# A change to a kernel

A Trainium2 kernel in raw Bass. Each change is traced through the code before it is run; then its result is given, and at the end why.

## The inputs

From the reference program:

~~~python
D_MODEL = 1024
BATCH = 1
SEQ = 256
DEPTH = 1
CTX_LEN = 256
GRID_W = 64
GLA_HEADS = 4
GLA_DK = 128
GLA_DV = 256
GLA_RANK = 16
GLA_TAU = 16.0
GLA_CHUNK = 64
GLA_QK = GLA_HEADS * GLA_DK
GLA_V = GLA_HEADS * GLA_DV
RET_HEADS = 4
RET_DK = 128
RET_DV = 256
RET_CHUNK = 128
RET_QK = RET_HEADS * RET_DK
RET_V = RET_HEADS * RET_DV
ROPE_BASE = 10000.0
N_GROUPS = 4
EXPERTS_PER_GROUP = 8
N_EXPERTS = N_GROUPS * EXPERTS_PER_GROUP
TOP_K = 2
EXPERT_FF = 256
MOE_BLOCK = 128
NORM_EPS = 1e-6
IN_SPLITS = (GLA_QK, GLA_QK, GLA_V, GLA_V, GLA_RANK, GLA_RANK,
             RET_QK, RET_QK, RET_V, RET_V, D_MODEL, D_MODEL)
IN_WIDTH = sum(IN_SPLITS)
HEAD_DIM = 64
ROPE_THETA = 10000.0
EPS = 1e-6
ATTN_SCALE = HEAD_DIM ** -0.5
Q_BLOCK = 128
DSA_HEADS = 8
DSA_Q_RANK = 256
DSA_KV_RANK = 128
IDX_HEADS = 8
IDX_DIM = 64
IDX_SCALE = IDX_HEADS ** -0.5 * IDX_DIM ** -0.5
DSA_TOPK_MAX = 256
NSA_HEADS = 8
NSA_KV_HEADS = 2
NSA_GROUP = NSA_HEADS // NSA_KV_HEADS
CMP_BLOCK = 32
def setup_inputs(seed=0):
    out = dict(first_inputs(seed))
    for name, value in second_inputs(seed + 1).items():
        if name != "x":
            out[name + "_2"] = value
    return out
def setup_inputs(seed=0):
    import zlib
    import numpy as np
    out = dict(_drawn_inputs(seed))
    spreads = {}
    factors = {'b_router_group': 8.0,
     'b_router_expert': 2.759,
     'norm1_g_2': 2.772,
     'dsa_cq_g_2': 3.261,
     'dsa_ckv_g_2': 8.0,
     'idx_k_ln_g_2': 3.867,
     'idx_k_ln_b_2': 4.706,
     'dsa_qn_g_2': 8.0,
     'dsa_kn_g_2': 8.0,
     'nsa_cmp_pe_2': 8.0,
     'nsa_qn_g_2': 8.0,
     'nsa_kn_g_2': 8.0,
     'norm2_g_2': 8.0,
     'mem_norm_g_2': 8.0,
     'xq_norm_g_2': 8.0,
     'xk_norm_g_2': 8.0,
     'norm3_g_2': 9.602}
    for name, (base, spread) in spreads.items():
        noise = np.random.default_rng([zlib.crc32(name.encode()), seed]).standard_normal(out[name].shape)
        drawn = base * np.exp(spread * noise) if base else spread * noise
        out[name] = __import__('jax').numpy.asarray(drawn.astype(out[name].dtype))
    for name, factor in factors.items():
        out[name] = (out[name] * factor).astype(out[name].dtype)
    return out
~~~

## The kernel

This version passes the check below. Parts that the changes do not touch are left out, as marked.

~~~python
import numpy as np
import concourse.bass as bass
from concourse import mybir
from contextlib import ExitStack
F32 = mybir.dt.float32
U32 = mybir.dt.uint32
ALU = mybir.AluOpType
ACT = mybir.ActivationFunctionType
AX = mybir.AxisListType
P = 128
L = 256
NT = L // P
D = 1024
KD = D // P
# ... lines 15 to 17 left out
EPS = 1e-6
GROUPS, PER_GROUP = 4, 8
EXPERTS, FF = 32, 256
PAIRS = EXPERTS // 2
CAP = 64
CT = CAP // NT
QUADS = PAIRS // 2
# ... lines 25 to 36 left out
RING = 6
# ... lines 38 to 115 left out
def plan():
# ... lines 117 to 159 left out
    sums.extend(["rt", "rank"])
    moe_at, moe_sums = len(freed), len(sums)
    for i in range(1, PAIRS, 2):
# ... lines 163 to 190 left out
SUMS, FREED, MOE_AT, MOE_SUMS = plan()
NO = {name: n for n, name in enumerate(SUMS)}
X_AT = NO["xkT1"] + 1
RAW = {"xk": (0, 0, 0), "rt": (4, 2, 2), "pj": (8, 5, 7), "xq": (12, 7, 9), "ff": (16, 11, 13)}
ADA_AT = len(FREED) + MOE_RING
def program(nc, stream, cdram, coldram, rowdram, biasdram, x, ctxt, cvec, wlr_d, wr_d, mem, wukv_d, out):
# ... lines 197 to 200 left out
    with st:
        def sb(name, shape):
            return st.enter_context(nc.sbuf_tensor(name, shape, F32))
        def sem(name):
            return st.enter_context(nc.semaphore(name))
        ring = sb("ring", [P, RING, TW])
# ... lines 207 to 214 left out
        rM = sb("rM", [P, 2])
# ... lines 216 to 218 left out
        ss = sb("ss", [P, 4])
        ms = sb("ms", [P, 4])
        rt = sb("rt", [P, 4])
        rs = sb("rs", [P, 4])
# ... lines 223 to 240 left out
        sp = sb("sp", [P, NT, 4])
# ... lines 242 to 262 left out
        QK, V, ST, FA, LC, LL, CX, SC, GT = 0, 4096, 8192, 12288, 14336, 16384, 18432, 24576, 25600
        xr = region(FA, 4, D)
        junk = region(ST, D)
        junk0 = region(QK + 512, D)
# ... lines 267 to 288 left out
        g1bc, g2bc = region(V, D), region(V + 1024, D)
# ... lines 290 to 292 left out
        hlat = region(ST + 2048, NT, D)
        xn2 = region(QK, NT, D)
# ... lines 295 to 301 left out
        ysb = region(LC + 2560, D)
# ... lines 303 to 312 left out
        memx = region(QK + 2048, NT, D)
# ... lines 314 to 321 left out
        R = region(17920, NT, 36, HD)
# ... lines 323 to 348 left out
        OA = region(0, NT, D)
        oT2 = region(2048, KD, L)
        xn3 = region(4608, NT, D)
        hT3 = region(FA, KD, L)
        qx, qxT = region(22528, NT, 512), region(23552, XH, L)
        xP = [region(24576, 512), region(25088, 512)]
        xPT = [region(25600, 512), region(26112, 512)]
        qsq = region(2048, NT * XH, XD)
        ox = region(0, NT, 512)
        oxT = region(1024, XH, L)
        ffh = region(LC, 32, L)
        bank = [st.enter_context(nc.psum_tensor(f"bank{k}", [P, 512], F32)) for k in range(8)]
        X, Y = bank[4], bank[5]
        O = [bank[6], bank[7]]
        acc = bank[4:8]
        tile_loaded = [sem(f"tile_loaded{k}") for k in range(RING)]
        tables_in, consts_in, x_in, out_done = sem("tables_in"), sem("consts_in"), sem("x_in"), sem("out_done")
        cv_in, cols_in, small_in = sem("cv_in"), sem("cols_in"), sem("small_in")
        rows_in, reload_in, bias_in, nfin_in = sem("rows_in"), sem("reload_in"), sem("bias_in"), sem("nfin_in")
        sum_ready, sum_taken = sem("sum_ready"), sem("sum_taken")
# ... lines 369 to 375 stand in the diff
        la_ready, ctxk_ready = sem("la_ready"), sem("ctxk_ready")
        factors, scores, scores_taken, values, values_taken = (
            sem("factors"), sem("scores"), sem("scores_taken"), sem("values"), sem("values_taken"))
        head_var, head_root, og_ready = sem("head_var"), sem("head_root"), sem("og_ready")
        gbc_ready, mod2_ready, y_done, res_done = sem("gbc_ready"), sem("mod2_ready"), sem("y_done"), sem("res_done")
        rt_sub, rt_exp, rt_dv, rt_ev = sem("rt_sub"), sem("rt_exp"), sem("rt_dv"), sem("rt_ev")
        oh_ready, over_ready, xn_ready, r0_ready = sem("oh_ready"), sem("over_ready"), sem("xn_ready"), sem("r0_ready")
        class Round:
            def __init__(self, tag):
                self.g_done, self.u_done = sem(tag + "gates_done"), sem(tag + "ups_done")
                self.xg_ready, self.xg_taken = sem(tag + "gathered"), sem(tag + "gathered_taken")
                self.t_ready, self.t_taken = sem(tag + "turned"), sem(tag + "turned_taken")
                self.y_ready, self.y_taken = sem(tag + "downs_done"), sem(tag + "downs_taken")
                self.p_ready, self.pw_ready = sem(tag + "places"), sem(tag + "weighted")
                self.sil_ready, self.hid_ready = sem(tag + "silus"), sem(tag + "hidden")
                self.added = sem(tag + "added")
        main, more = Round("moe_"), Round("more_")
        main.ahead, more.ahead = 0, 2
        moved = sem("moved")
        spare_loaded = [sem(f"spare_loaded{k}") for k in range(RING)]
        more_loaded = [sem(f"more_loaded{k}") for k in range(RING)]
        more_spare = [sem(f"more_spare{k}") for k in range(RING)]
# ... lines 398 to 413 left out
        act_step, dve_step = sem("act_step"), sem("dve_step")
        block = st.enter_context(nc.Block())
        @block.sync
        def _(sp):
            def load(t):
                if t >= RING:
                    kind, n = FREED[t - RING]
                    sp.wait_ge({"sum": sum_ready, "xv": xv_ready, "g": main.g_done, "u": main.u_done,
                                "y": main.y_ready, "ffo": ffo_done}[kind], n)
                at = t if t < MOE_AT + MOE_RING else t + MOE_RING
                sp.dma_start(ring[:, t % RING, :], stream[at]).then_inc(tile_loaded[t % RING], 16)
            def load_spare(s):
                sp.dma_start(spare[s], stream[MOE_AT + s]).then_inc(spare_loaded[s], 16)
            sp.dma_start(memx, mem.rearrange("b (i p) d -> p (b i) d", p=P)).then_inc(mem_in, 16)
            def load_ada(h):
                for g in range(4):
                    sp.dma_start(ada1[4 * h + g], stream[ADA_AT + 4 * h + g]).then_inc(ada_in[h], 16)
            branches = MOE_AT - 12
# ... lines 432 to 437 stand in the diff
                if t == branches + 1:
                    sp.wait_ge(sum_ready, NO["m7"] + 1)
                    load_spare(0)
                if t == branches + 5:
                    sp.wait_ge(sum_ready, NO["ot7"] + 1)
                    load_spare(1)
                    sp.wait_ge(values_taken, 8)
                    load_spare(2)
            sp.wait_ge(y_done, 8)
            for s in range(3, RING):
                load_spare(s)
            for s in range(RING):
                kind, n = FREED[MOE_AT + s - RING]
                assert kind == "sum"
                sp.wait_ge(sum_ready, n)
                p = (MOE_AT + s) % RING
                sp.dma_start(ring[:, p, :], stream[MOE_AT + RING + s]).then_inc(tile_loaded[p], 16)
            with sp.Fori(1, QUADS) as q:
                for h in range(2):
                    for s in range(RING):
                        if s < 4:
                            sp.wait_ge((main.g_done, main.u_done)[s // 2], q * 2 + (h - 1))
                        else:
                            sp.wait_ge(main.y_ready, q * 4 + (2 * h - 2))
                        p = (MOE_AT + s) % RING
                        dst, landed = ((spare[s], spare_loaded[s]), (ring[:, p, :], tile_loaded[p]))[h]
                        sp.dma_start(dst, stream[q * (2 * RING) + (MOE_AT + RING * h + s)]).then_inc(landed, 16)
            sp.wait_ge(over_ready, 1)
            over = sp.value_load(over_i[0:1, 0:1], min_val=0, max_val=1)
            with sp.If(over > 0):
                sp.wait_ge(main.y_ready, 2 * PAIRS)
                with sp.Fori(0, L // CAP - 1) as r:
                    with sp.Fori(0, QUADS) as q:
                        for h in range(2):
                            for s in range(RING):
                                if s < 4:
                                    sp.wait_ge((more.g_done, more.u_done)[s // 2], r * PAIRS + (q * 2 + (h + 1)))
                                else:
                                    sp.wait_ge(more.y_ready, r * (2 * PAIRS) + (q * 4 + (2 * h + 2)))
                                p = (MOE_AT + s) % RING
                                dst, landed = ((spare[s], more_spare[s]), (ring[:, p, :], more_loaded[p]))[h]
                                sp.dma_start(dst, stream[q * (2 * RING) + (MOE_AT + RING * h + s)]).then_inc(landed, 16)
                sp.wait_ge(more.y_ready, 2 * PAIRS * (L // CAP - 1) + 4)
            for t in range(MOE_AT + MOE_RING, len(FREED)):
                load(t)
            for i in range(NT):
                sp.wait_ge(x_final, 2 * i + 2)
                sp.dma_start(out[0, P * i:P * i + P, :], hlat[:, i, :]).then_inc(out_done, 16)
            sp.wait_ge(out_done, 16 * NT)
        @block.gpsimd
        def _(pool):
# ... lines 489 to 500 left out
            for i in range(NT):
                pool.wait_ge(squares, 18 + i + 1)
                pool.tensor_scalar(hlat[:, i, :], hlat[:, i, :], rA[:, i:i + 1], None, ALU.mult).then_inc(x2_ready, 1)
            pool.wait_ge(sum_taken, NO["qi1"] + 1)
            turns = Count()
            for i in range(NT):
                src, dst = R[:, i, 16:24, :], R2[:, i, 16:24, :]
                cb = C("cos2")[:, 32 * i:32 * i + 32].unsqueeze(1).broadcast_to([P, H2, 32])
                sb_ = C("sin2")[:, 32 * i:32 * i + 32].unsqueeze(1).broadcast_to([P, H2, 32])
                x1, x2 = src[:, :, 0:32], src[:, :, 32:64]
                for half, (u, v, op) in enumerate(((x1, x2, ALU.subtract), (x2, x1, ALU.add))):
                    pool.tensor_tensor(pt1, u, cb, ALU.mult).then_inc(pool_step, 1)
                    turns.one()
                    pool.tensor_tensor(pt2, v, sb_, ALU.mult).then_inc(pool_step, 1)
                    pool.wait_ge(pool_step, turns.one())
                    pool.tensor_tensor(dst[:, :, 32 * half:32 * half + 32], pt1, pt2, op).then_inc(pool_step, 1)
                    pool.wait_ge(pool_step, turns.one())
            pool.memset(pool_mark[:, :], 0.0).then_inc(idx_q_ready, 1)
        @block.scalar
        def _(act):
            step = Count()
# ... lines 522 to 529 stand in the diff
            taken = Count()
            def take(name):
                assert NO[name] == taken.n, (name, SUMS[taken.n])
                act.wait_ge(sum_ready, NO[name] + 1)
                return bank[NO[name] % NB]
            def copy(name, dst, func=ACT.Copy, scale=1.0, two=256):
                b = take(name)
                act.activation(dst, b[:, :].rearrange("p (a b) -> p a b", b=two), func, scale=scale).then_inc(sum_taken, 1)
                taken.one()
            def turn_scaled(name, dst, k, gain):
                b = take(name)
                for n in range(2):
                    act.activation(dst[:, 2 * k + n, :], b[:, 256 * n:256 * n + 256], ACT.Copy,
                                   scale=col(gain, 2 * k + n)).then_inc((act_step, sum_taken)[n], 1)
                step.one()
                taken.one()
            act.wait_ge(cv_in, 16)
# ... lines 547 to 550 left out
            loads = Count()
            act.wait_ge(tables_in, 16)
            def preload(func):
                n = loads.one() - 1
                act.activation(warm[:, n:n + 1], ones[:, 0:1], func)
            def row_squares(src, n, junk=junk):
                for i in range(n):
                    act.activation(junk, src[:, i, :], ACT.Square, accum_out=ss[:, i:i + 1]).then_inc(squares, 1)
                    act.wait_ge(squares, sq.one())
            preload(ACT.Sqrt)
            act.wait_ge(cols_in, 16)
            for k in (0, 2):
                act.wait_ge(raw_ready, k + 1)
                for n in range(2):
                    ins = act.activation(mT2[:, 2 * k + n, :], bank[4 + k][:, 256 * n:256 * n + 256], ACT.Copy,
                                         scale=col("mem_norm", 2 * k + n))
                ins.then_inc(raw_act, 1)
# ... lines 568 to 583 stand in the diff
            act.activation(ada_rows[:, 0:256], bank[4][:, 0:256], ACT.Copy).then_inc(rows_ready, 1)
# ... lines 585 to 590 stand in the diff
            act.wait_ge(ada_ready, 2)
            act.activation(ada_rows[:, 256:512], bank[5][:, 0:256], ACT.Copy).then_inc(rows_ready, 1)
            act.dma_start(consts[:, 7 * P:], cdram[:, 7 * P:]).then_inc(consts_in, 16)
            act.wait_ge(mod_ready, 2)
            for k in range(0, KD, 2):
                act.wait_ge(x_ready, k + 1)
                for c, h in ((1, hc), (0, hl)):
                    ins = act.activation(h[:, k, :], bank[(X_AT + k) % NB][:, 256 * (1 - c):256 * (1 - c) + 256], ACT.Identity,
                                         bias=mod1[:, 2 * k + c:2 * k + c + 1],
                                         scale=mod1[:, 16 + 2 * k + c:16 + 2 * k + c + 1])
                ins.then_inc(x_act, 1)
            act.wait_ge(xv_ready, 1)
            for i in range(NT):
                ins = act.activation(vx[:, i, TC:2 * TC], bank[7][:, 256 * i:256 * i + 256], ACT.Copy, scale=rM[:, i:i + 1])
            b = take("lr")
            act.activation(lrT[0:64, 0:256], b[0:64, 0:256], ACT.Copy).then_inc(sum_taken, 1)
# ... lines 607 to 649 left out
            def decays(h):
                b = take(f"fac{h}")
                B = b[:, :].rearrange("p (d t) -> p d t", d=2)
# ... lines 653 to 664 left out
                for d in range(2):
# ... lines 666 to 678 left out
                    last = act.activation(f[:, d, 896:1024], B[:, d, near:near + 128], ACT.Exp,
                                          scale=1.0 / TAU, bias=m[:, 1, d, 2:3])
                    if d == 0:
                        last.then_inc(act_step, 1)
                        step.one()
                    else:
                        last.then_inc(sum_taken, 1)
# ... lines 686 to 708 left out
            preload(ACT.Sqrt)
            act.wait_ge(head_var, 1)
            act.activation(hr[:, :], hv[:, :], ACT.Sqrt).then_inc(head_root, 1)
# ... lines 712 to 752 left out
            preload(ACT.Sqrt)
# ... lines 754 to 756 left out
            def piece_squares(src, junk, accum):
                act.activation(junk, src, ACT.Square, accum_out=accum).then_inc(squares, 1)
                act.wait_ge(squares, sq.one())
            def residual_squares(k):
                act.wait_ge(res_done, k + 1)
                for i in range(NT):
                    piece_squares(hlat[:, i, 256 * k:256 * k + 256], region(QK + 1024 + 256 * i, 256), sp[:, i, k:k + 1])
# ... lines 764 to 766 left out
            raw_turned("rt", 0, h2T, mod2[:, 8:9])
            residual_squares(2)
            raw_turned("rt", 1, h2T, mod2[:, 10:11])
            raw_turned("rt", 2, h2T, mod2[:, 12:13])
            residual_squares(3)
            act.wait_ge(means, 3)
            act.activation(rt[:, 0:2], ms[:, 0:2], ACT.Sqrt).then_inc(roots, 1)
# ... lines 774 to 784 left out
            def experts(R, r):
                def gathered(q, fill, n):
                    act.wait_ge(R.xg_ready, n)
                    b = bank[1 + fill % 2]
                    for m in range(2):
                        k = 2 * fill + m
                        ins = act.activation(xgs[q][:, k, :].rearrange("p (e j c) -> p j e c", e=4, j=NT),
                                             b[:, 256 * m:256 * m + 256].rearrange("p (j e c) -> p j e c", e=4, j=NT),
                                             ACT.Identity, bias=mod2[:, k:k + 1], scale=mod2[:, 8 + k:9 + k])
                        if m == 1:
                            ins.then_inc(R.xg_taken, 1)
                fills = 2 * PAIRS + 4
                for f in range(4):
                    gathered(0, f, r * fills + (f + 1))
                with act.Fori(0, QUADS // 2) as i:
                    for n in range(4):
                        q, h = divmod(n, 2)
                        act.wait_ge(R.u_done, r * PAIRS + (i * 4 + (n + 1 + R.ahead)))
                        act.wait_ge(R.hid_ready, r * (PAIRS + 1) + (i * 4 + (n + 1)))
                        act.activation(sil, bank[0][:, 0:FF], ACT.Silu).then_inc(R.sil_ready, 1)
                        gathered(1 - q, 2 * h, r * fills + (i * 8 + (2 * n + 5)))
                        act.wait_ge(R.t_ready, r * PAIRS + (i * 4 + (n + 1)))
                        act.activation(hT_PT, bank[3][:, 0:384], ACT.Copy).then_inc(R.t_taken, 1)
                        gathered(1 - q, 2 * h + 1, r * fills + (i * 8 + (2 * n + 6)))
            preload(ACT.Silu)
            experts(main, 0)
            act.wait_ge(over_ready, 1)
            over = act.value_load(over_i[0:1, 0:1], min_val=0, max_val=1)
            with act.If(over > 0):
                with act.Fori(0, L // CAP - 1) as r:
                    experts(more, r)
                act.wait_ge(more.added, L // CAP)
            preload(ACT.Sqrt)
# ... lines 818 to 824 left out
            act.wait_ge(main.added, 1)
# ... lines 826 to 834 left out
            for n in range(4):
                piece_squares(acc[n][:, :], junk[:, 0:512], sp[:, n // 2, n % 2:n % 2 + 1])
            act.wait_ge(means, 4)
            act.activation(rt[:, 0:2], ms[:, 0:2], ACT.Sqrt).then_inc(roots, 1)
            for i in range(NT):
                act.wait_ge(t_ready, i + 1)
                piece_squares(hlat[:, i, :], junk, ss[:, i:i + 1])
            act.wait_ge(means, 5)
            act.activation(rt[:, 0:2], ms[:, 0:2], ACT.Sqrt).then_inc(roots, 1)
# ... lines 844 to 849 left out
            act.activation(hrt[:, 42:48], hms[:, 42:48], ACT.Sqrt).then_inc(head_rt, 1)
# ... lines 851 to 862 left out
            act.activation(hrt[:, 0:16], hms[:, 0:16], ACT.Sqrt).then_inc(head_rt, 1)
# ... lines 864 to 874 left out
            act.activation(hrt[:, 16:32], hms[:, 16:32], ACT.Sqrt).then_inc(act_step, 1)
            step.one()
            act.activation(hrt[:, 40:42], hms[:, 40:42], ACT.Sqrt).then_inc(head_rt, 1)
# ... lines 878 to 880 left out
            act.activation(hrt[:, 32:40], hms[:, 32:40], ACT.Sqrt).then_inc(head_rt, 1)
            act.wait_ge(sum_taken, taken.n)
            act.activation(gates, p2[:, :, 1736:1760].rearrange("p i (h c) -> p i h c", c=3), ACT.Sigmoid).then_inc(gates_ready, 1)
            preload(ACT.Sqrt)
# ... lines 885 to 892 left out
            act.activation(hrt[0:NCMP, 48:50], hms[0:NCMP, 48:50], ACT.Sqrt).then_inc(head_rt, 1)
# ... lines 894 to 944 left out
            preload(ACT.Sqrt)
# ... lines 946 to 948 left out
            def chunk_squares(k):
                act.wait_ge(sum_taken, NO[f"ao{k}"] + 1)
                for i in range(NT):
                    piece_squares(hlat[:, i, 256 * k:256 * k + 256], tm[1][:, 256 * i:256 * i + 256], sp[:, i, k:k + 1])
# ... lines 953 to 960 left out
            act.wait_ge(means, 6)
            act.activation(rt[:, 0:2], ms[:, 0:2], ACT.Sqrt).then_inc(roots, 1)
# ... lines 963 to 966 left out
            act.activation(hrt[:, 0:8], hms[:, 0:8], ACT.Sqrt).then_inc(head_rt, 1)
# ... lines 968 to 989 left out
            preload(ACT.Sqrt)
# ... lines 991 to 993 left out
            def half_squares(n):
                act.wait_ge(sum_taken, NO[f"xp{n // 2}{n % 2}"] + 1)
                piece_squares(hlat[:, n % 2, 512 * (n // 2):512 * (n // 2) + 512], tm[n % 2], sp[:, n % 2, n // 2:n // 2 + 1])
# ... lines 997 to 1004 left out
            act.wait_ge(means, 7)
            act.activation(rt[:, 0:2], ms[:, 0:2], ACT.Sqrt).then_inc(roots, 1)
# ... lines 1007 to 1010 left out
        def _(pe):
            t = Count()
            done = Count()
            def tile():
                n = t.n
                pe.wait_ge(tile_loaded[n % RING], 16 * (n // RING + 1))
                t.one()
                return ring[:, n % RING, :].rearrange("p (k n) -> p k n", k=KD)
# ... lines 1019 to 1100 left out
            def turn_x(k):
                if k >= NB:
                    pe.wait_ge((x_act, x_dve)[k % 2], (k - NB) // 2 + 1)
                for i in range(4):
                    mm = pe.transpose(bank[(X_AT + k) % NB][:, 128 * i:128 * i + 128], xr[:, i, 128 * k:128 * k + 128], ident)
# ... lines 1106 to 1113 left out
            pe.wait_ge(normed, 4)
# ... lines 1115 to 1137 left out
            pe.wait_ge(own_in, 16)
# ... lines 1139 to 1202 left out
            for i in range(8):
# ... lines 1204 to 1208 left out
                if i < HEADS:
                    F = f.rearrange("p (d s) -> p d s", d=2)
# ... lines 1211 to 1280 left out
            for j in range(4):
                token_rows(f"wo{j}", tile(), yT)
                if j >= 1:
                    pe.wait_ge(res_done, j)
                    if j == 3:
                        raw_turned("rt", 0)
                    turn_raw(j - 1, bank[4 + 2 * ((j - 1) % 2)], bank[5 + 2 * ((j - 1) % 2)])
            b = fresh("rt")
            for c in range(4):
# ... lines 1290 to 1292 left out
                if c < 3:
                    raw_turned("rt", c)
                else:
                    pe.wait_ge(raw_dve, RAW["rt"][2] + 5)
# ... lines 1297 to 1310 left out
            assert t.n == MOE_AT and done.n == MOE_SUMS
            pe.wait_ge(sum_taken, MOE_SUMS - 1)
            def experts(R, r, ring_sem, spare_sem, base):
# ... lines 1314 to 1321 left out
                def scatter():
                    for n in range(2):
                        for j in range(NT):
                            own = slice(2 * CT * j, 2 * CT * j + 2 * CT)
                            mm = pe.matmul(acc[2 * j + n][:, :], hT_PT[own, 256:384], ysb[own, 512 * n:512 * n + 512],
                                           start=False, stop=False, skip_group_check=True)
                    return mm
                fills = 2 * PAIRS + 4
# ... lines 1330 to 1334 left out
                with pe.Fori(0, QUADS // 2) as i:
                    for n in range(4):
                        q, h = divmod(n, 2)
                        def weights(s):
# ... lines 1339 to 1341 left out
                            p = (MOE_AT + s) % RING
# ... lines 1343 to 1345 left out
                        pe.wait_ge(R.hid_ready, r * (PAIRS + 1) + (i * 4 + (n + 1)))
# ... lines 1347 to 1356 left out
                        pe.wait_ge(R.y_taken, r * (2 * PAIRS + 2) + (i * 8 + (2 * n + 2)))
                        gather(2 * h)
                        scatter()
                        pe.wait_ge(R.hid_ready, r * (PAIRS + 1) + (i * 4 + (n + 2)))
                        pe.wait_ge(R.pw_ready, r * QUADS + (i * 2 + (q + 1)))
                        for f in range(2):
                            pe.transpose(bank[3][:, 128 * f:128 * f + 128], hid[:, 128 * f:128 * f + 128], ident)
                        pe.transpose(bank[3][:, 256:384], Pw[:, 128 * h:128 * h + 128], ident).then_inc(R.t_ready, 1)
                        gather(2 * h + 1)
                        pe.wait_ge(R.t_taken, r * PAIRS + (i * 4 + (n + 1)))
                        wd = [weights(4 + e).rearrange("p (k n) -> p k n", k=2) for e in range(2)]
                        for m in range(2):
                            pe.wait_ge(R.xg_taken, r * fills + (i * 8 + (2 * n + 5 + m)))
                            for k in range(2):
                                for j in range(NT):
                                    for e in range(2):
                                        to, of = CT * (2 * j + e), 128 * k + CT * (2 * e + j)
                                        mm = pe.matmul(bank[1 + m][to:to + CT, :], hT_PT[:, of:of + CT],
# ... lines 1375 to 1391 stand in the diff
                    pe.wait_ge(u_dve, k // 2 + 1)
                    pe.wait_ge(u_act, k // 2 + 1)
                b = bank[(NO["pj0"] + k) % NB]
                turn_raw(k, b[:, 0:256], b[:, 256:512])
            w = tile()
            b = fresh("pj0")
            for c in range(4):
                pe.wait_ge((raw_act, raw_dve)[c % 2], RAW["pj"][1 + c % 2] + c // 2 + 1)
                mm = token_chunk(b, w, h1T, c)
            mm.then_inc(sum_ready, 1)
            for j in range(1, 4):
                token_rows(f"pj{j}", tile(), h1T)
            pe.wait_ge(cT_ready, 1)
            for name, tiles in (("cT0", (0, 1)), ("cT1", (2,))):
                b = fresh(name)
                for n, f in enumerate(tiles):
# ... lines 1408 to 1414 left out
            w = ring[:, (t.n - 1) % RING, :].rearrange("p (k n) -> p k n", k=2)
# ... lines 1416 to 1436 left out
            for kv, name in enumerate(("ck", "cv")):
                tile()
                w = ring[:, (t.n - 1) % RING, :].rearrange("p (l e) -> p l e", l=32)
# ... lines 1440 to 1592 left out
            for j in range(2):
                tile()
                w = ring[:, (t.n - 1) % RING, :].rearrange("p (k n) -> p k n", k=4)
# ... lines 1596 to 1615 left out
                feature_rows(f"ff{j}", tile(), hT3)
            for q in range(16):
                tile()
                w = ring[:, (t.n - 1) % RING, :].rearrange("p (k n) -> p k n", k=2)
                pe.wait_ge(ff_ready, q + 1)
                for j in range(NT):
                    for n in range(2):
                        for k in range(2):
                            mm = pe.matmul(acc[2 * j + n][:, :], ffh[:, 2 * q + k, 128 * j:128 * j + 128],
                                           w[:, k, 512 * n:512 * n + 512], start=(q == 0 and k == 0), stop=(q == 15 and k == 1))
                    if q == 15 and j == 0:
                        mm.then_inc(tile0_done, 1)
                mm.then_inc(ffo_done, 1)
            assert done.n == len(SUMS) and t.n == len(FREED)
        @block.vector
        def _(dve):
            step = Count()
# ... lines 1633 to 1639 stand in the diff
                dve.reciprocal(rs[:, 0:many], rt[:, 0:many]).then_inc(dve_step, 1)
                dve.wait_ge(dve_step, step.one())
            dve.wait_ge(cols_in, 16)
            for k in (1, 3):
                dve.wait_ge(raw_ready, k + 1)
                for n in range(2):
# ... lines 1646 to 1656 stand in the diff
            W(dve.tensor_reduce(hms[:, 0:8], ksq, AX.X, ALU.add))
            dve.tensor_scalar(hms[:, 0:8], hms[:, 0:8], 1.0 / XD, EPS, ALU.mult, ALU.add).then_inc(head_ms, 1)
# ... lines 1659 to 1664 stand in the diff
                dve.wait_ge(adaT_ready, b2 + 1)
                turned1 = bank[(6, 4)[b2]][:, 0:256].rearrange("p (n g r) -> p g n r", n=2, g=4)
                ins = dve.tensor_tensor(m1[:, 8 * b2:8 * b2 + 8, :].rearrange("p (g n) c -> p g n c", n=2),
                                        turned1[:, :, :, 0:2],
                                        bias1[:, 8 * b2:8 * b2 + 8, :].rearrange("p (g n) c -> p g n c", n=2),
                                        ALU.add)
                if b2 == 0:
                    ins.then_inc(mod_ready, 1)
            W(ins)
            dve.scalar_tensor_tensor(m1[:, 8:16, :], m1[:, 8:16, :], 1.0,
                                     cols_of("norm_mix").unsqueeze(2).broadcast_to([P, 8, 2]),
                                     ALU.add, ALU.mult).then_inc(mod_ready, 1)
            dve.wait_ge(mod_ready, 2)
            for k in range(1, KD, 2):
                dve.wait_ge(x_ready, k + 1)
                for c, h in ((1, hc), (0, hl)):
# ... lines 1681 to 1705 left out
            def gla_factors(h):
                dve.wait_ge(sum_taken, NO[f"fac{h}"] + 1)
                F = fac[h % 2].rearrange("p (d s) -> p d s", d=2)
# ... lines 1709 to 1713 left out
                for d in range(2):
# ... lines 1715 to 1717 left out
                    last = dve.tensor_tensor(F[:, d, 896:1024], F[:, d, 896:1024], gk[:, h, near:near + 128], ALU.mult)
                    if d == 0:
                        last.then_inc(dve_step, 1)
                        step.one()
                    else:
                        last.then_inc(factors, 1)
# ... lines 1724 to 1742 left out
            for i in range(8):
# ... lines 1744 to 1763 left out
                for j in range(NT):
# ... lines 1765 to 1769 left out
                    if i < HEADS:
                        last = dve.tensor_tensor(og[j][:, i, :], o, gate[i % 2][:, j, :], ALU.mult)
                    else:
                        last = dve.scalar_tensor_tensor(og[j][:, i, :], o, mvv[:, i, j, 0:1], gate[i % 2][:, j, :],
                                                        ALU.subtract, ALU.mult)
                    if j == 0:
                        last.then_inc(dve_step, 1)
                        step.one()
                    else:
                        last.then_inc(values_taken, 1)
# ... lines 1780 to 1787 left out
            dve.tensor_scalar(hv[:, :], hv[:, :], EPS, None, ALU.add).then_inc(head_var, 1)
            dve.wait_ge(head_root, 1)
            dve.reciprocal(hv[:, :], hr[:, :]).then_inc(dve_step, 1)
# ... lines 1791 to 1823 left out
            dve.memset(hT_PT, 0.0).then_inc(main.y_taken, 1)
            dve.memset(ysb, 0.0).then_inc(main.y_taken, 1)
            W(dve.memset(hid, 0.0))
            dve.memset(sil, 0.0).then_inc(main.hid_ready, 1)
# ... lines 1828 to 1831 left out
            def pieces_root(n, when, many, r, r_ready=None):
                dve.wait_ge(squares, when)
                W(dve.tensor_reduce(ss[:, 0:2], sp[:, :, 0:many], AX.X, ALU.add))
                dve.tensor_scalar(ms[:, 0:2], ss[:, 0:2], 1.0 / D, EPS, ALU.mult, ALU.add).then_inc(means, 1)
                dve.wait_ge(roots, n)
                ins = dve.reciprocal(r, rt[:, 0:2])
# ... lines 1838 to 1842 left out
            for j in range(4):
# ... lines 1844 to 1851 left out
                if j >= 1:
                    raw_turned("rt", j - 1, h2T, mod2[:, 8 + 2 * j - 1:8 + 2 * j])
            dve.wait_ge(raw_ready, RAW["rt"][0] + 4)
# ... lines 1855 to 1863 left out
            dve.wait_ge(sum_ready, NO["rt"] + 1)
            for j in range(NT):
                ins = dve.scalar_tensor_tensor(lg[:, j, :], bank[NO["rt"] % NB][:, 64 * j:64 * j + 36], r0[:, j:j + 1],
                                               rowc[:, :], ALU.mult, ALU.add)
            ins.then_inc(sum_taken, 1)
            dve.wait_ge(sum_taken, NO["rt"] + 1)
# ... lines 1870 to 1912 left out
            S(dve.reciprocal(r2[9], r2[8]))
# ... lines 1914 to 1929 left out
            def experts(R, r, first):
                def per_expert(v, j, e):
                    return v[:, j, bass.ds(e, 4)].unsqueeze(2).broadcast_to([P, 4, CT])
                def of_tile(j):
                    return Pm[:, j, :].rearrange("p (e c) -> p e c", e=4)
                def places(e, n):
                    for j in range(NT):
                        ins = dve.tensor_tensor(of_tile(j), per_expert(pos, j, e), slots, ALU.is_equal)
                        if j == 1:
                            ins.then_inc(R.p_ready, 1)
                            dve.wait_ge(R.p_ready, n)
                if not first:
                    dve.wait_ge(R.added, r + 1)
                    dve.tensor_scalar(pos, pos, -float(CT), None, ALU.add).then_inc(moved, 1)
                    dve.wait_ge(moved, r + 1)
                    dve.memset(hT_PT, 0.0).then_inc(R.y_taken, 1)
                    dve.memset(ysb, 0.0).then_inc(R.y_taken, 1)
                places(0, r * (QUADS + 1) + 1)
                if first:
                    overflow()
                else:
                    dve.memset(sil, 0.0).then_inc(R.hid_ready, 1)
                with dve.Fori(0, QUADS // 2) as i:
                    for n in range(4):
                        q, h = divmod(n, 2)
                        if h == 0:
                            for j in range(NT):
                                ins = dve.tensor_tensor(
                                    Pw.rearrange("p (h j x) -> p j h x", h=2, j=NT)[:, j, :, :].rearrange("p h (e c) -> p h e c", e=2),
                                    of_tile(j).rearrange("p (h e) c -> p h e c", h=2),
                                    per_expert(cw, j, i * 8 + 4 * q).rearrange("p (h e) c -> p h e c", h=2), ALU.mult)
                            ins.then_inc(R.pw_ready, 1)
                            dve.wait_ge(R.pw_ready, r * QUADS + (i * 2 + (q + 1)))
                            dve.wait_ge(R.xg_taken, r * (2 * PAIRS + 4) + (i * 8 + (4 * q + 4)))
                            places(i * 8 + (4 * q + 4), r * (QUADS + 1) + (i * 2 + (q + 2)))
                        dve.wait_ge(R.u_done, r * PAIRS + (i * 4 + (n + 1 + R.ahead)))
                        dve.wait_ge(R.sil_ready, r * PAIRS + (i * 4 + (n + 1)))
                        dve.tensor_tensor(hid, sil, bank[0][:, FF:2 * FF], ALU.mult).then_inc(R.hid_ready, 1)
                        for m in range(2):
                            dve.wait_ge(R.y_ready, r * (2 * PAIRS) + (i * 8 + (2 * n + m + 1 + 2 * R.ahead)))
                            dve.tensor_tensor(ysb[:, 512 * m:512 * m + 512], bank[1 + m][:, :],
                                              g2bc[:, 512 * m:512 * m + 512], ALU.mult).then_inc(R.y_taken, 1)
            experts(main, 0, True)
            over = dve.value_load(over_i[0:1, 0:1], min_val=0, max_val=1)
            with dve.If(over > 0):
                dve.wait_ge(main.added, 1)
                dve.memset(sil, 0.0).then_inc(more.added, 1)
                with dve.Fori(0, L // CAP - 1) as r:
                    experts(more, r, False)
                dve.wait_ge(more.added, L // CAP)
            dve.wait_ge(main.added, 1)
# ... lines 1981 to 1992 left out
            dve.wait_ge(squares, 18)
            W(dve.tensor_reduce(ss[:, 2:4], sp[:, :, 0:2], AX.X, ALU.add))
            dve.tensor_scalar(ms[:, 0:2], ss[:, 2:4], 1.0 / D, EPS, ALU.mult, ALU.add).then_inc(means, 1)
            dve.wait_ge(roots, 4)
            dve.reciprocal(rA[:, :], rt[:, 0:2]).then_inc(rA_ready, 1)
            dve.wait_ge(rA_ready, 1)
            W(dve.tensor_tensor(ms[:, 2:4], rA[:, :], rA[:, :], ALU.mult))
            dve.wait_ge(squares, 20)
            W(dve.tensor_tensor(ms[:, 2:4], ms[:, 2:4], ss[:, 0:2], ALU.mult))
            dve.tensor_scalar(ms[:, 0:2], ms[:, 2:4], 1.0 / D, EPS, ALU.mult, ALU.add).then_inc(means, 1)
            dve.wait_ge(roots, 5)
            W(dve.reciprocal(r1[:, :], rt[:, 0:2]))
# ... lines 2005 to 2021 left out
            S(dve.tensor_scalar(hms[:, 42:44], mvv[:, 0, :, 1], EPS, None, ALU.add))
            step.one()
            S(dve.tensor_scalar(m4[:, :, 0:1], m4[:, :, 0:1], 1.0 / 256, EPS, ALU.mult, ALU.add))
            step.one()
            dve.wait_ge(dve_step, step.n)
            dve.tensor_scalar(m4[:, :, 1:2], m4[:, :, 1:2], 1.0 / 128, EPS, ALU.mult, ALU.add).then_inc(head_ms, 1)
            dve.wait_ge(head_rt, 2)
            W(dve.reciprocal(hms[:, 42:48], hrt[:, 42:48]))
# ... lines 2030 to 2087 left out
            dve.tensor_scalar(hms[:, 0:16], hms[:, 0:16], 1.0 / HD, EPS, ALU.mult, ALU.add).then_inc(head_ms, 1)
            rotate_heads(34, 36, doubled=True)
            dve.wait_ge(head_rt, 3)
            W(dve.reciprocal(hms[:, 0:16], hrt[:, 0:16]))
# ... lines 2092 to 2094 left out
            dve.memset(ss[:, 3:4], 0.0).then_inc(heads_ready, 1)
# ... lines 2096 to 2099 left out
            W(dve.tensor_scalar(hms[:, 16:32], hms[:, 16:32], 1.0 / HD, EPS, ALU.mult, ALU.add))
            dve.tensor_scalar(hms[:, 40:42], hms[:, 40:42], 1.0 / HD, EPS, ALU.mult, ALU.add).then_inc(head_ms, 1)
            dve.wait_ge(head_rt, 4)
            S(dve.reciprocal(hms[:, 40:42], hrt[:, 40:42]))
            step.one()
            W(dve.reciprocal(hms[:, 16:32], hrt[:, 16:32]))
# ... lines 2106 to 2108 left out
            dve.memset(ss[:, 3:4], 0.0).then_inc(heads_ready, 1)
# ... lines 2110 to 2118 left out
            dve.tensor_scalar(hms[:, 32:40], hms[:, 32:40], 1.0 / HD, EPS, ALU.mult, ALU.add).then_inc(head_ms, 1)
# ... lines 2120 to 2128 left out
            W(dve.reciprocal(hms[:, 32:40], hrt[:, 32:40]))
            head_norm(26, 34, 2, 32, [(26, 30, "kn_slc"), (30, 34, "kn_win")])
            rotate_heads(26, 34, doubled=True)
            dve.memset(ss[:, 3:4], 0.0).then_inc(heads_ready, 1)
# ... lines 2133 to 2135 left out
            dve.tensor_scalar(hms[0:NCMP, 48:50], hms[0:NCMP, 48:50], 1.0 / HD, EPS, ALU.mult, ALU.add).then_inc(head_ms, 1)
            dve.wait_ge(head_rt, 6)
            W(dve.reciprocal(hms[0:NCMP, 48:50], hrt[0:NCMP, 48:50]))
# ... lines 2139 to 2142 left out
            dve.memset(ss[:, 3:4], 0.0).then_inc(kc_ready, 1)
# ... lines 2144 to 2175 left out
            W(dve.reciprocal(crs, crs))
# ... lines 2177 to 2186 left out
            dve.memset(ss[:, 3:4], 0.0).then_inc(o_taken, 1)
            def finish(g):
# ... lines 2189 to 2191 left out
                W(dve.reciprocal(r, r))
# ... lines 2193 to 2254 left out
            dve.tensor_scalar(hms[:, 0:8], hms[:, 0:8], 1.0 / XD, EPS, ALU.mult, ALU.add).then_inc(head_ms, 1)
            dve.wait_ge(head_rt, 7)
            W(dve.reciprocal(hms[:, 0:8], hrt[:, 0:8]))
# ... lines 2258 to 2265 left out
            W(dve.reciprocal(ssum[:, 0:8], ssum[:, 0:8]))
# ... lines 2267 to 2301 left out
def stream_of(a):
# ... lines 2303 to 2322 left out
    for i in range(PAIRS):
        for name, cut in (("w_expert_gate", column_tile), ("w_expert_up", column_tile), ("w_expert_down", row_tile)):
            s += [cut(a[name][0, 2 * i + e], 0) for e in range(2)]
    win2 = np.zeros((D, 1792), np.float32)
# ... lines 2327 to 2368 left out
def kernel(**inputs):
# ... lines 2370 to 2376 left out
    out = nc.dram_tensor("out", (1, L, D), F32, kind="ExternalOutput").ap()
# ... lines 2378 to 2380 left out
~~~

## The check

Each version is built for the chip and then run in the instruction-level simulator with its race detector on. The run must end, and the outputs must be finite and agree with the reference within bounds. A version can fail by a data race, a semaphore race, a deadlock, NaN or inf, wrong values, a read of memory that it has not written, or a refusal by the build. The simulator fills memory that was never written with NaN and refuses most reads of bytes that still belong to an earlier tile.

## Change 1, to the kernel above

~~~diff
--- before.py
+++ after.py
@@ -369,7 +369,7 @@
         ada_ready, rows_ready, adaT_ready, mod_ready = sem("ada_ready"), sem("rows_ready"), sem("adaT_ready"), sem("mod_ready")
         ada_in, xv_ready = [sem("ada_low_in"), sem("ada_high_in")], sem("xv_ready")
         x_ready, x_act, x_dve, sc_zero = sem("x_ready"), sem("x_act"), sem("x_dve"), sem("sc_zero")
-        own_in = sem("own_in")
+        own_in, rM_ready = sem("own_in"), sem("rM_ready")
         sc_ready = sem("sc_ready")
         squares, means, roots, normed = sem("squares"), sem("means"), sem("roots"), sem("normed")
         lr_ones, rows_zero = sem("lr_ones"), sem("rows_zero")
@@ -432,6 +432,8 @@
             for t in range(MOE_AT):
                 if t == 2:
                     load_ada(0)
+                    sp.dma_start(xr[:, 2:4, :], x.rearrange("b (i p) d -> p (b i) d", p=P)).then_inc(x_in, 16)
+                    sp.dma_start(xr[:, 0:2, :], ctxt.rearrange("b (i p) d -> p (b i) d", p=P)).then_inc(x_in, 16)
                 elif t == 3:
                     load_ada(1)
                 load(t)
@@ -522,8 +524,6 @@
             act.dma_start(consts[:, 0:7 * P], cdram[:, 0:7 * P]).then_inc(tables_in, 16)
             act.dma_start(cv[:, :], cvec).then_inc(cv_in, 16)
             act.dma_start(cols[:, :], coldram).then_inc(cols_in, 16)
-            act.dma_start(xr[:, 2:4, :], x.rearrange("b (i p) d -> p (b i) d", p=P)).then_inc(x_in, 16)
-            act.dma_start(xr[:, 0:2, :], ctxt.rearrange("b (i p) d -> p (b i) d", p=P)).then_inc(x_in, 16)
             act.dma_start(wlr[0:65, :], wlr_d[:, 0:1024]).then_inc(small_in, 16)
             act.dma_start(wr[:, :], wr_d).then_inc(small_in, 16)
             act.dma_start(wukv[:, :], wukv_d).then_inc(small_in, 16)
@@ -568,16 +568,13 @@
             row_squares(memx, 2, junk0)
             act.wait_ge(means, 1)
             act.activation(rt[:, 0:2], ms[:, 0:2], ACT.Sqrt).then_inc(roots, 1)
-            act.wait_ge(x_in, 32)
-            row_squares(xr, 4, junk0)
-            act.wait_ge(means, 2)
-            act.activation(rt[:, 0:4], ms[:, 0:4], ACT.Sqrt).then_inc(roots, 1)
             def copy_rows(name, dst, r):
                 b = take(name)
                 for i in range(NT):
                     ins = act.activation(dst[:, i, :], b[:, 256 * i:256 * i + 256], ACT.Copy, scale=r[:, i:i + 1])
                 ins.then_inc(sum_taken, 1)
                 taken.one()
+            act.wait_ge(rM_ready, 1)
             for j in range(2):
                 copy_rows(f"xk{j}", kx[:, :, TC * j:TC * j + TC], rM)
             act.wait_ge(ada_ready, 1)
@@ -585,6 +582,10 @@
             act.dma_start(wlr_own[0:65, :], wlr_d[:, 1024:2048]).then_inc(own_in, 16)
             act.wait_ge(head_ms, 1)
             act.activation(hrt[:, 0:8], hms[:, 0:8], ACT.Sqrt).then_inc(head_rt, 1)
+            act.wait_ge(x_in, 32)
+            row_squares(xr, 4, junk0)
+            act.wait_ge(means, 2)
+            act.activation(rt[:, 0:4], ms[:, 0:4], ACT.Sqrt).then_inc(roots, 1)
             copy_rows("xv0", vx[:, :, 0:TC], rM)
             for k in range(2):
                 copy(f"xkT{k}", kxT[:, 2 * k:2 * k + 2, :], scale=col("xk_g", 0))
@@ -1375,17 +1376,20 @@
                                                        wd[e][:, k, 512 * m:512 * m + 512], start=(k == 0), stop=(k == 1),
                                                        skip_group_check=True)
                             mm.then_inc(R.y_ready, 1)
-                pe.wait_ge(R.y_taken, r * (2 * PAIRS + 2) + (2 * PAIRS + 2))
-                scatter().then_inc(R.added, 1)
+                def last():
+                    pe.wait_ge(R.y_taken, r * (2 * PAIRS + 2) + (2 * PAIRS + 2))
+                    scatter().then_inc(R.added, 1)
+                return last
             pe.wait_ge(xn_ready, 2)
-            experts(main, 0, tile_loaded, spare_loaded, lambda s: 16 * ((MOE_AT + s) // RING + 1))
+            main_last = experts(main, 0, tile_loaded, spare_loaded, lambda s: 16 * ((MOE_AT + s) // RING + 1))
             pe.wait_ge(over_ready, 1)
             over = pe.value_load(over_i[0:1, 0:1], min_val=0, max_val=1)
+            main_last()
             with pe.If(over > 0):
                 for s_ in (more.g_done, more.u_done, more.y_ready, more.y_ready) * 2:
                     pe.matmul(bank[3][0:1, 0:2], ident[:, 0:1], ident[:, 0:2], start=True, stop=True).then_inc(s_, 1)
                 with pe.Fori(0, L // CAP - 1) as r:
-                    experts(more, r, more_loaded, more_spare, lambda s: 16)
+                    experts(more, r, more_loaded, more_spare, lambda s: 16)()
             t.n += MOE_RING
             for k in range(4):
                 if k % 2 == 0:
@@ -1633,7 +1637,7 @@
             def W(ins):
                 ins.then_inc(dve_step, 1)
                 dve.wait_ge(dve_step, step.one())
-            def root_means(n, when, many, rs=rs):
+            def root_means(n, when, many, rs):
                 dve.wait_ge(squares, when)
                 dve.tensor_scalar(ms[:, 0:many], ss[:, 0:many], 1.0 / D, EPS, ALU.mult, ALU.add).then_inc(means, 1)
                 dve.wait_ge(roots, n)
@@ -1646,11 +1650,10 @@
                     ins = dve.tensor_scalar(mT2[:, 2 * k + n, :], bank[4 + k][:, 256 * n:256 * n + 256],
                                             col("mem_norm", 2 * k + n), None, ALU.mult)
                 ins.then_inc(raw_dve, 1)
-            root_means(1, 2, 2, rM)
-            dve.wait_ge(x_in, 32)
-            root_means(2, 6, 4, rs)
-            for i in range(4):
-                dve.tensor_scalar(xr[:, i, :], xr[:, i, :], rs[:, i:i + 1], None, ALU.mult).then_inc(normed, 1)
+            dve.wait_ge(squares, 2)
+            dve.tensor_scalar(ms[:, 0:2], ss[:, 0:2], 1.0 / D, EPS, ALU.mult, ALU.add).then_inc(means, 1)
+            dve.wait_ge(roots, 1)
+            dve.reciprocal(rM[:, :], rt[:, 0:2]).then_inc(rM_ready, 1)
             dve.wait_ge(sum_taken, NO["xk1"] + 1)
             k8 = kx.rearrange("p i (h e) -> p (i h) e", h=XH)
             W(dve.tensor_tensor(ksq, k8, k8, ALU.mult))
@@ -1659,6 +1662,10 @@
             dve.wait_ge(head_rt, 1)
             W(dve.reciprocal(hms[:, 0:8], hrt[:, 0:8]))
             dve.tensor_tensor(k8, k8, hms[:, 0:8].unsqueeze(2).broadcast_to([P, 8, XD]), ALU.mult).then_inc(kx_ready, 1)
+            dve.wait_ge(x_in, 32)
+            root_means(2, 6, 4, rs)
+            for i in range(4):
+                dve.tensor_scalar(xr[:, i, :], xr[:, i, :], rs[:, i:i + 1], None, ALU.mult).then_inc(normed, 1)
             m1 = mod1[:, :].rearrange("p (k c) -> p k c", c=2)
             bias1 = cols[:, 0:16].unsqueeze(2).broadcast_to([P, 16, 2])
             for b2 in range(2):
~~~

### Trace

1. Hunks in order.
- New semaphore `rM_ready`.
- The `x` and `ctxt` loads into `xr` (`x_in`, 16 each) go from the ACT queue to the SP queue at `t == 2`, after `load_ada(0)`.
- ACT: the `x_in` wait, the four `xr` squares (`junk0`, `ss[:, 0:4]`) and root 2 move from before the `xk` copies to after `head_rt` 1. A wait on `rM_ready` 1 precedes the `xk` copies.
- PE: the end of `experts` becomes the returned `last()`. The main one is called after `value_load`, and the overflow one at once inside its loop.
- DVE: `root_means` loses its default `rs`. Root 1 is written inline with `rM_ready`. Root 2 and the scaling of `xr` move after `kx_ready`.

2. Who writes `xr`, and when? `xr = region(FA, 4, D)` covers 12288 to 16384. Both DMAs are issued by SP with no wait before them. Loads with t below RING = 6 wait on nothing, so issue is not blocked. Two DMAs share `x_in`, but every printed reader waits for the full 32, which needs all sixteen increments of each. No partial value is used. Could the `ada1` tiles share these bytes? In the old order both sets were also in flight or live before `normed`, and no wait ordered `load_ada` after the `xr` readers. An overlap would already have been an unordered write. The destinations are SBUF and the sources DRAM, with no transpose or cast, so SP may issue them.

3. ACT and DVE on root 1. ACT squares `memx` twice (`squares` 1, 2). DVE waits for 2, writes `ms[:, 0:2]` and increments `means` to 1. ACT writes `rt[:, 0:2]` and increments `roots` to 1. DVE writes `rM` and increments `rM_ready`. ACT's `copy_rows("xk0", ..., rM)` reads `rM` after `act.wait_ge(rM_ready, 1)`. That closes the read formerly covered through `means` 2. The removed `dve_step` increment goes together with its `step.one()`, because both sat inside `root_means`, so the step count stays matched.

4. Does the second root overwrite something still being read?
- `rt[:, 0:4]`: ACT writes it after `rM_ready` 1, hence after DVE's reciprocal has finished reading `rt[:, 0:2]`.
- `ss[:, 0:4]`: ACT had waited for `means` 1, so DVE's read of `ss[:, 0:2]` is complete.
- `ms[:, 0:4]`: DVE writes it after having waited for `roots` 1, so ACT's first read is complete.
- `hms` and `hrt` are separate from these four.

5. Counts. `squares` goes 1, 2, then 3 to 6; `root_means(2, 6, 4, rs)` waits for 6. `means` 2 and `roots` 2 still come before those numbered 3. `head_ms` 1 and `head_rt` 1 are unchanged. `normed` reaches 4 after four scales. Each scale reads `rs` after the `dve_step` wait inside `root_means`.

6. Is there a cycle? ACT: `rM_ready`, copies of xk0 and xk1, `ada_ready` 1, `head_ms` 1, `head_rt`, `x_in`, four squares, `means` 2, `roots` 2, xv0. DVE: `sum_taken` for xk1, ksq, `head_ms`, `head_rt` 1, `kx_ready`, `x_in`, `squares` 6, `means` 2, `roots` 2, `normed`. Each wait is met by an earlier item on the other engine. PE is the remaining party: `pe.wait_ge(normed, 4)` must not precede the sums xk0, xk1 or the first ada product. `X_AT = NO["xkT1"] + 1` places the turned x after xkT1 in the bank order, which fits sums coming first. The PE lines around that wait are left out, so this order is inferred from the printed numbering.

7. `junk0` is columns 512 to 1536 of the arena. It is now written while more data may be live.
- `mT2`: ACT wrote its even parts before `row_squares(memx, 2, junk0)` and PE used them afterwards. An overlap would already have damaged it.
- `memx` begins at 2048, so it is clear.
- `ksq`: `W(dve.tensor_reduce(hms[:, 0:8], ksq, ...))` completes before `head_ms` is incremented, and ACT has waited for `head_ms` 1. Even shared bytes would be ordered.
- `kx` and the first half of `ada_rows` are newly written before these squares. Their placement lines are left out. `kx` has to live until `kxT` is formed and is written by DVE beside the squares. The printed lines show no overlap; this is the least certain place.

8. The later DVE work. The additions from banks 6 and 4 into `m1` remain after `normed` in DVE order, with `adaT_ready` waits unchanged. `mod_ready` therefore still gates ACT and DVE on the turned x. ACT's wait for `mod_ready` 2 lies after all the moved lines, and DVE reaches it without anything from that later ACT point.

9. `root_means` without a default: would a caller omit `rs`? Roots 4 and 5 are printed inline, `pieces_root` has a root-number argument for pieces, and root 1 is inline. The only printed caller left passes `rs`. No missing argument shows.

10. PE tail. `last` captures `R`, `r` and `scatter`. For main it waits `main.y_taken` at 2·16 + 2 = 34: two memset increments plus 32 scalings. It reads `hT_PT` and `ysb`, then gives `main.added` 1. It comes after `over_ready` 1, which DVE produces in `overflow()` before its loop, so there is no dependence on `main.added`. The `value_load` between writes neither operand.

11. Is `main.added` emitted on both branches? `main_last()` stands before `with pe.If(over > 0)`, so DVE's wait inside its own `If` and the waits outside are both met. In the overflow loop `experts(...)()` calls the closure within the same iteration, with the same `r`: wait 34·(r + 1), as before. The priming matmuls use bank 3 after the main scatter, which uses banks 4 to 7. Weight tiles are released through `y_ready`, untouched by the deferral.

12. Weighing. Root buffers, counts, the moved DMAs and the deferred scatter all close. The riskiest new access is the `xr` squares into `junk0` after `kx`, `ksq` and `ada_rows` are written. `ksq` is closed by `head_ms`; nothing printed makes the others overlap. The riskiest read, `rM` on ACT, is closed by `act.wait_ge(rM_ready, 1)`. The forecast is that the check passes, with residual doubt for the unseen arena placement and PE order.

Verdict before the run: it passes the check (chance of passing: 85 in 100).

### Result

The version passed the check. It also gave the right result on a Trainium2 chip.

## Why change 1 passed

A near version failed with a data race:

~~~text
RaceCondition: Single-core race (core 0)
READ(rM) without proper synchronization with prior op WRITE(rM) which is DVE instruction #6, but this READ is only synchronized with DVE instructions through #5.
Prior Instruction I-5927 : DVE Reciprocal wait:S[roots]>=1 out=[dt.float32@rM_set:[[2, 128], [1, 2]]] in=[dt.float32@rt_set:[[4, 128], [1, 2]]]  update:S[dve_step]++1
Current Instruction I-647 : ACT Activation wait:S[sum_ready]>=1 out=[dt.float32@arena_set+4096:[[26624, 128], [1, 256]]] in=[dt.float32@bank0_set:[[512, 128], [1, 256]], 0, dt.float32@rM_set:[[2, 128], [1, 1]], 0] func=ActivationFunctionType.Copy 
~~~

From that version to this one:

~~~diff
--- before.py
+++ after.py
@@ -370,5 +370,5 @@
         ada_in, xv_ready = [sem("ada_low_in"), sem("ada_high_in")], sem("xv_ready")
         x_ready, x_act, x_dve, sc_zero = sem("x_ready"), sem("x_act"), sem("x_dve"), sem("sc_zero")
-        own_in = sem("own_in")
+        own_in, rM_ready = sem("own_in"), sem("rM_ready")
         sc_ready = sem("sc_ready")
         squares, means, roots, normed = sem("squares"), sem("means"), sem("roots"), sem("normed")
@@ -575,4 +575,5 @@
                 ins.then_inc(sum_taken, 1)
                 taken.one()
+            act.wait_ge(rM_ready, 1)
             for j in range(2):
                 copy_rows(f"xk{j}", kx[:, :, TC * j:TC * j + TC], rM)
@@ -1637,5 +1638,5 @@
                 ins.then_inc(dve_step, 1)
                 dve.wait_ge(dve_step, step.one())
-            def root_means(n, when, many, rs=rs):
+            def root_means(n, when, many, rs):
                 dve.wait_ge(squares, when)
                 dve.tensor_scalar(ms[:, 0:many], ss[:, 0:many], 1.0 / D, EPS, ALU.mult, ALU.add).then_inc(means, 1)
@@ -1650,5 +1651,8 @@
                                             col("mem_norm", 2 * k + n), None, ALU.mult)
                 ins.then_inc(raw_dve, 1)
-            root_means(1, 2, 2, rM)
+            dve.wait_ge(squares, 2)
+            dve.tensor_scalar(ms[:, 0:2], ss[:, 0:2], 1.0 / D, EPS, ALU.mult, ALU.add).then_inc(means, 1)
+            dve.wait_ge(roots, 1)
+            dve.reciprocal(rM[:, :], rt[:, 0:2]).then_inc(rM_ready, 1)
             dve.wait_ge(sum_taken, NO["xk1"] + 1)
             k8 = kx.rearrange("p i (h e) -> p (i h) e", h=XH)
~~~

The moved block took a hidden ordering with it. ACT used to wait for `means` 2 before `copy_rows("xk0", ...)`. DVE raised `means` to 2 only after its own `dve_step` wait on the reciprocal that writes `rM`. With the x statistics moved later, ACT reaches the copies having waited only for `means` 1, which precedes that reciprocal.

`act.wait_ge(rM_ready, 1)`, met by `dve.reciprocal(rM[:, :], rt[:, 0:2]).then_inc(rM_ready, 1)`, restores the edge.

The near version shows the gap. Its DVE Reciprocal I-5927 updates `dve_step`, on which ACT does not wait there, and ACT I-647 reads `rM` after `sum_ready` 1 alone. The counts fit: four `mT2` scalings, then the `means` tensor_scalar as #5 and the reciprocal as #6. ACT was synchronised through #5.

The rule follows from the message: a cross-engine read needs a wait on an increment made by the writer or by something ordered after it. The same wait protects `rt[:, 0:2]` from ACT's second root, since the increment sits on the instruction that reads it.

The trace in hindsight. The forecast was right. Step 3 decided it: it names the cover lost with `means` 2 and the wait that replaces it. Step 6 has one false sentence, "Each wait is met by an earlier item on the other engine": `x_in` is met by DMAs issued on SP, and `ada_ready` is not raised by any printed ACT or DVE line. Step 11's "Weight tiles are released through `y_ready`" is true only of the two down tiles of each six: in SP's expert loops the gate and up tiles (`s < 4`) wait on `g_done` and `u_done`. The deferral leaves those untouched too, so the conclusion stands. The recounts of `squares` 6, `normed` 4, `main.y_taken` 34 and 34·(r + 1) hold.

Steps 6 (PE order), 7 (places of `kx` and `ada_rows`) and 10 (`overflow()`) rested on left-out lines. The pass settles that the run neither deadlocks nor shows a harmful overlap with `junk0`. Whether the inputs took the overflow branch is not shown.

To carry over. When a statistics block moves later on one engine, list each wait that leaves with it and find which earlier results of the other engine it covered. Each read left ahead of the block needs a wait on the increment of the instruction that writes its operand, or on something ordered after it.
